# A change to a kernel

A Trainium2 kernel in Tile for eight cores. Each change is traced through the code before it is run; then its result is given, and at the end why.

## The inputs

From the reference program:

~~~python
D_MODEL = 1024
BATCH = 1
SEQ = 1024
DEPTH = 1
CHUNK = 64
Q_BLOCK = 128
PLE_DIM = 256
ROPE_THETA = 10000.0
DA_HEADS = 4
DA_QK_DIM = 64
DA_V_DIM = 128
DA_QK_W = DA_HEADS * 2 * DA_QK_DIM
DA_V_W = DA_HEADS * DA_V_DIM
ML_HEADS = 4
ML_DIM = 128
ML_W = ML_HEADS * ML_DIM
ML_CONV = 4
D_FF = 2816
FF_CONV = 3
EPS = 1e-6
IN_SIZES = (DA_QK_W, DA_QK_W, DA_V_W, 2 * ML_W, ML_W, ML_W, 2 * ML_HEADS, D_MODEL, D_MODEL)
N_IN = DA_QK_W * 2 + DA_V_W + 2 * ML_W + ML_W + ML_W + 2 * ML_HEADS + 2 * D_MODEL
kernel_name = "diffattn_mlstm_gated_hybrid_block"
_first_inputs = setup_float32
_narrow_inputs = setup_float32
~~~

The reference program's inputs, by name, type and shape, before any split over the cores:

~~~text
x: bfloat16 [1, 1024, 1024]
p: bfloat16 [1, 1, 1024, 256]
norm1_g: bfloat16 [1, 1024]
w_in: bfloat16 [1, 1024, 5640]
b_if: bfloat16 [1, 8]
conv_m_w: bfloat16 [1, 4, 1024]
lam_q1: bfloat16 [1, 64]
lam_k1: bfloat16 [1, 64]
lam_q2: bfloat16 [1, 64]
lam_k2: bfloat16 [1, 64]
da_norm_g: bfloat16 [1, 128]
ml_norm_g: bfloat16 [1, 128]
w_ya: bfloat16 [1, 512, 1024]
w_yb: bfloat16 [1, 512, 1024]
w_o: bfloat16 [1, 1024, 1024]
norm2_g: bfloat16 [1, 1024]
w_up: bfloat16 [1, 1024, 5632]
conv_f_w: bfloat16 [1, 3, 2816]
conv_f_b: bfloat16 [1, 2816]
w_down: bfloat16 [1, 2816, 1024]
w_ple: bfloat16 [1, 256, 1024]
w_pg: bfloat16 [1, 1024, 1024]
final_g: bfloat16 [1024]
~~~

## The kernel

This version passes the check below.

~~~python
import math
import numpy as np
import ml_dtypes
from concourse import mybir
import concourse.bass as bass
ACT = mybir.ActivationFunctionType
OP = mybir.AluOpType
AX = mybir.AxisListType
BF = mybir.dt.bfloat16
F32 = mybir.dt.float32
RG = [list(range(8))]
ALL8 = ("core_a", "core_b", "hbm")
EPS = 1e-6
NEG = -1.0e30
def input_shard_spec():
    return {"x": (None, ("core_a", "core_b", "hbm"), None)}
def _bf(a):
    return np.ascontiguousarray(a).astype(ml_dtypes.bfloat16)
def _tables():
    inv = 10000.0 ** (-np.arange(0, 64, 2, dtype=np.float64) / 64)
    ang = np.arange(1024)[None, :] * inv[np.arange(128) % 32][:, None]
    cs = np.concatenate([np.cos(ang), np.sin(ang)], axis=1).astype(np.float32)
    cb = np.zeros((8, 128, 274))
    for c in range(8):
        cb_ = cb[c]
        cb_[:, 273] = 1.0 if c else 0.0
        for p in range(128):
            if p % 64 < 32:
                cb_[p + 32, p] = -1.0
            else:
                cb_[p - 32, p] = 1.0
        s = np.arange(128)[:, None]
        t = np.arange(128)[None, :]
        cb_[:, 128:256] = np.where(s <= t, 0.0, NEG)
        for b in range(8):
            for o in (0, 64):
                cb_[o + b, 256 + b] = NEG
                cb_[o + b, 264 + b] = 1.0
    triu = (np.arange(128)[:, None] <= np.arange(128)[None, :])
    cf = np.concatenate([triu, np.eye(128)], axis=1).astype(np.float32)
    return cs, _bf(cb), cf
def kernel(tc, ins, outs):
    nc = tc.nc
    out = outs[0][0]
    V, S, T, G = nc.vector, nc.scalar, nc.tensor, nc.gpsimd
    SY = nc.sync
    pid = nc.partition_id()
    hid = pid % 4
    kind = pid // 4
    t_cs, t_cb, t_cf = _tables()
    I32 = mybir.dt.int32
    NE = 4
    def bc(ap, shape, axis):
        return ap.unsqueeze(axis).broadcast_to(shape)
    def exchange(dst, src, repeat=None, rearrange=None, stream=None, behind=None):
        kw = dict(stream=stream) if stream is not None else {}
        with tc.collective(replica_groups=RG, shared_outs=[dst], sems=1, **kw) as cc:
            (r,) = cc.sems
            a = dict(repeat=repeat) if repeat else dict(rearrange=rearrange)
            inc = cc.remote_dma_broadcast_einops(dst, src, remote_sem=r, **a)
            if behind:
                send = next(i for i in reversed(nc.cur_bb.bb.instructions) if "RemoteDMABroadcast" in type(i).__name__ or "Trigger" in type(i).__name__)
                with tc.issue_after(send):
                    behind()
            cc.wait_inc(r, inc, acquire=[dst])
    AG = "R p f -> S p R f"
    A2A = "R p S f -> S p R f"
    with (
        tc.tile_pool(name="cst", bufs=1) as cst,
        tc.tile_pool(name="pw", bufs=1) as pw,
    ):
        ms = tc.manual_schedule(engines={mybir.EngineType.SP})
        ms.__enter__()
        s1m = tc.tile_pool(name="s1", bufs=1)
        s1 = s1m.__enter__()
        pms = []
        def psum(name, bufs):
            m = tc.tile_pool(name=name, bufs=bufs, space=bass.MemoryType.PSUM)
            pms.append(m)
            return m.__enter__()
        w1 = s1.tile([128, 8, 128], BF, name="w1")
        w0 = s1.tile([128, 8, 136], BF, name="w0")
        w2 = s1.tile([128, 8, 128], BF, name="w2")
        w3 = s1.tile([128, 8, 128], BF, name="w3")
        cs = s1.tile([128, 2, 1024], F32, name="cs")
        W = {n: s1.tile([128, 8, 128], BF, name="w" + n) for n in ("ga", "gb")}
        pmm = psum("pmm", 3)
        ptr = psum("ptr", 2)
        psm = psum("psm", 1)
        x = ins["x"][0]
        xt = cst.tile([128, 1024], BF, name="xt")
        SY.dma_start(out=xt[:], in_=x)
        ident = cst.tile([128, 128], BF, name="ident")
        SY.dma_start(out=ident[:], in_=nc.inline_tensor(_bf(np.eye(128)), name="c_id")[:])
        g1b = s1.tile([128, 1024], BF, name="g1b")
        SY.dma_start(out=g1b[:], in_=ins["norm1_g"][0].partition_broadcast(128))
        w_in = ins["w_in"][0].rearrange("(k p) n -> p k n", p=128)
        def wload(t, c):
            SY.dma_start(out=t, in_=w_in[:, :, bass.ds(c, 128)])
        base = hid * 128 + kind * 1536
        wload(w1[:], base + 512)
        wload(w0[:, :, 0:128], base + 1024)
        SY.dma_start(out=w0[:, :, 128:136], in_=w_in[:, :, 3584:3592])
        NV = 106
        vrows = s1.tile([NV, 128], BF, name="vrows")
        SY.dma_start(out=vrows[0:66, :], in_=ins["conv_f_w"][0].rearrange("t (c p) -> (t c) p", p=128))
        SY.dma_start(out=vrows[66:88, :], in_=ins["conv_f_b"][0].rearrange("(c p) -> c p", p=128))
        SY.dma_start(out=vrows[88:96, :], in_=ins["norm2_g"][0].rearrange("(c p) -> c p", p=128))
        SY.dma_start(out=vrows[96:100, :], in_=ins["conv_m_w"][0][:, bass.ds(hid * 128, 128)])
        SY.dma_start(out=vrows[100:104, :], in_=ins["conv_m_w"][0][:, bass.ds(hid * 128 + 512, 128)])
        SY.dma_start(out=vrows[104:105, :], in_=ins["da_norm_g"][:, :])
        SY.dma_start(out=vrows[105:106, :], in_=ins["ml_norm_g"][:, :])
        cb = cst.tile([128, 274], BF, name="cb")
        rotm, mmask, mk, flag = cb[:, 0:128], cb[:, 128:256], cb[:, 256:272].rearrange("p (c b) -> p c b", c=2), cb[:, 272:274].bitcast(F32)
        bif = s1.tile([128, 8], BF, name="bif")
        lamt = s1.tile([1, 4, 64], BF, name="lamt")
        cf = s1.tile([128, 256], F32, name="cf")
        triut, idf = cf[:, 0:128], cf[:, 128:256]
        cosk, sink = cs[:, 0, :], cs[:, 1, :]
        onesf = cst.tile([128, 128], F32, name="onesf")
        V.memset(onesf[:], 1.0)
        onesbb = cst.tile([128, 128], BF, name="onesbb")
        V.memset(onesbb[:], 1.0)
        RS = 1.0 / 16
        def rsqrt(y, x, n):
            t = cst.tile([128, 132], F32, name="rsq_t", bufs=1) if n > 4 else cst.tile([128, 4], F32, name="rsq_s", bufs=4)
            t = t[:, 0:n]
            V.tensor_scalar(y.bitcast(I32), x.bitcast(I32), -0.5, 1597463007.0, OP.mult, OP.add)
            for c in (-3.0, -12.0):
                if n == 1:
                    V.scalar_tensor_tensor(t, y, x, y, OP.mult, OP.mult)
                else:
                    V.tensor_tensor(t, y, x, OP.mult)
                    V.tensor_tensor(t, t, y, OP.mult)
                V.scalar_tensor_tensor(y, t, c, y, OP.add, OP.mult)
        junk = s1.tile([128, 1024], BF, name="junk", tag="P0", bufs=2)
        ss = s1.tile([128, 1], F32, name="ss1")
        S.activation(ss[:], onesf[:, 0:1], ACT.Square)
        sb = s1.tile([128, 1], F32, name="sb1")
        S.activation(junk[:, 0:512], xt[:, 0:512], ACT.Square, scale=0.5, accum_out=ss[:])
        V.tensor_tensor_reduce(out=junk[:, 512:1024], in0=xt[:, 512:1024], in1=xt[:, 512:1024], scale=0.25, scalar=256 * EPS, op0=OP.mult, op1=OP.add, accum_out=sb[:])
        hm = s1.tile([128, 1040], BF, name="hm")
        ptx = psm.tile([128, 512], F32, name="sm")
        for k in range(8):
            T.matmul(ptx[:, 2 * k:2 * k + 2], xt[:, k * 128:(k + 1) * 128], ident[:, 126:128], start=True, stop=True)
        V.tensor_tensor(ss[:], ss[:], sb[:], OP.add)
        rs1 = s1.tile([128, 1], F32, name="rs1")
        rsqrt(rs1[:], ss[:], 1)
        hs = s1.tile([128, 1024], BF, name="hs", tag="Wc", bufs=2)
        pt = ptr.tile([128, 8, 128], BF, name="pt")
        hf = s1.tile([128, 256], F32, name="hf", tag="P1", bufs=2)
        S.mul(hf[:], xt[:, 768:1024], rs1[:])
        G.tensor_tensor(hs[:, 768:1024], hf[:], g1b[:, 768:1024], OP.mult)
        for sl in (slice(0, 384), slice(384, 768)):
            V.scalar_tensor_tensor(hs[:, sl], xt[:, sl], rs1[:], g1b[:, sl], OP.mult, OP.mult)
        pt2 = ptr.tile([128, 8, 128], BF, name="pt")
        for k in range(8):
            lastt = T.transpose((pt, pt2)[k // 4][:, k % 4, :], hs[:, k * 128:(k + 1) * 128], ident[:])
        V.tensor_copy(hm[:, 0:512], pt[:, 0:4, :].rearrange("p k t -> p (k t)"))
        lasth = S.copy(hm[:, 512:1024], pt2[:, 0:4, :].rearrange("p k t -> p (k t)"))
        S.copy(hm[:, 1024:1040], ptx[:, 0:16])
        hTx = s1.tile([128, 8, 1040], BF, name="hT")
        hT = hTx[:, :, 0:1024].rearrange("p r (k t) -> p r k t", t=128)
        exchange(hTx[:], hm[:], repeat=AG)
        V.tensor_copy(w2[0:1, 0, 0:2], hm[0:1, 511:513])
        wload(w2[:], base)
        SY.dma_start(out=bif[:], in_=ins["b_if"][0].partition_broadcast(128))
        SY.dma_start(out=cb[:], in_=nc.inline_tensor(t_cb, name="c_cb")[bass.ds(pid, 1)].rearrange("o p f -> (o p) f"))
        SY.dma_start(out=cs[:].rearrange("p a b -> p (a b)"), in_=nc.inline_tensor(t_cs, name="c_cs")[:])
        SY.dma_start(out=cf[:], in_=nc.inline_tensor(t_cf, name="c_cf")[:])
        for n, k in enumerate(("lam_q1", "lam_k1", "lam_q2", "lam_k2")):
            SY.dma_start(out=lamt[:, n, :], in_=ins[k][:, :])
        wload(w3[:], hid * 128 + 3072)
        wload(W["ga"][:], pid * 128 + 3592)
        wload(W["gb"][:], pid * 128 + 4616)
        pp = cst.tile([128, 256], BF, name="pp")
        SY.dma_start(out=pp[:], in_=ins["p"][0, 0][bass.ds(pid * 128, 128), :])
        wy = pw.tile([128, 8, 1024], BF, name="wy")
        G.tensor_copy(wy[0:1, 0, 0:1], hTx[0:1, 0, 0:1])
        SY.dma_start(out=wy[:, 0:4, :], in_=ins["w_ya"][0].rearrange("(k p) n -> p k n", p=128))
        SY.dma_start(out=wy[:, 4:8, :], in_=ins["w_yb"][0].rearrange("(k p) n -> p k n", p=128))
        wo = pw.tile([128, 8, 1024], BF, name="wo")
        SY.dma_start(out=wo[:], in_=ins["w_o"][0].rearrange("(k p) n -> p k n", p=128))
        w_up = ins["w_up"][0].rearrange("(k p) n -> p k n", p=128)
        wff = []
        def ffload(pool, g, tag, after=None):
            u = pool.tile([128, 2, 8, 256], BF, name=f"wu{g}", tag=f"wu{tag}")
            if after is not None:
                G.tensor_copy(u[0:1, 0, 0, 0:1], after[0:1, 0, 0:1])
            SY.dma_start(out=u[:, 0], in_=w_up[:, :, g * 256:(g + 1) * 256])
            SY.dma_start(out=u[:, 1], in_=w_up[:, :, 2816 + g * 256:2816 + (g + 1) * 256])
            d = pool.tile([128, 2, 1024], BF, name=f"wd{g}", tag=f"wd{tag}")
            SY.dma_start(out=d[:], in_=ins["w_down"][0][g * 256:(g + 1) * 256, :].rearrange("(k p) n -> p k n", p=128))
            wff.append((u, d))
        for g in range(NE):
            ffload(pw, g, g)
        fgb = cst.tile([128, 1024], BF, name="fgb")
        SY.dma_start(out=fgb[:], in_=ins["final_g"][:].partition_broadcast(128))
        vec = cst.tile([128, NV], F32, name="vec")
        xT = cst.tile([128, 8, 132], BF, name="xT")
        pt = pmm.tile([128, 8, 128], BF, name="mm")
        with tc.issue_after(lastt.ins):
            for k in range(8):
                T.transpose(pt[:, k, :], xt[:, k * 128:(k + 1) * 128], ident[:])
        with tc.issue_after(lasth.ins):
            S.copy(xT[:, :, 2:130], pt[:])
        def warm(pool):
            p = pool.tile([128, 512], F32, name="mm")
            for _ in range(13):
                T.matmul(p[:], hm[:, 0:128], hm[:, 0:512], start=True, stop=True)
        def vectors(pool, name):
            pv = pool.tile([128, 1024], BF, name=name)
            T.transpose(pv[:, 0:NV], vrows[:], ident[0:NV, 0:NV])
            V.tensor_copy(vec[:], pv[:, 0:NV])
            V.tensor_scalar(xT[:, :, 0:2], hTx[:, bass.ds((pid + 7) % 8, 1), 1024:1040].rearrange("p o (k t) -> p (o k) t", t=2), flag, None, OP.mult)
        def all_tok(k, c):
            return hT[:, 4 * c:4 * c + 4, k, :]
        def proj(pool, name, w, c):
            p = pool.tile([128, 512], F32, name=name)
            for k in range(8):
                T.matmul(p[:], w[:, k, 0:128], all_tok(k, c), start=(k == 0), stop=(k == 7))
            return p
        oX = cst.tile([128, 8, 130], BF, name="oX")
        rX = cst.tile([128, 8, 130], BF, name="rX")
        gst = cst.tile([128, 8, 2, 130], BF, name="gst")
        rgt = cst.tile([128, 8, 2, 130], BF, name="rgt")
        rg = [rgt[:, :, n, :] for n in range(2)]
        V.memset(oX[:, 0, 0:2], 0.0)
        V.memset(gst[:, 0, :, 0:2], 0.0)
        def merge_gates(pmm, lastx):
            for n, w in enumerate((W["ga"], W["gb"])):
                for c in range(2):
                    p = proj(pmm, "mm", w, c)
                    S.activation(gst[:, 4 * c:4 * c + 4, n, 2:130], p[:].rearrange("p (b t) -> p b t", t=128), ACT.Tanh, scale=0.5)
            with tc.issue_after(lastx.ins):
                V.tensor_copy(gst[:, 1:8, :, 0:2], gst[:, 0:7, :, 128:130])
        def attention(psc, pwt, pmm, psm):
            warm(pmm)
            kT = [s1.tile([128, 1028], BF, name=f"kT{m}", tag=f"A{m}") for m in range(2)]
            qT = [s1.tile([128, 1028], BF, name=f"qT{m}", tag=f"B{m}") for m in range(2)]
            for m in range(2):
                o = 64 - 64 * m
                for t, c in ((kT[m], 0), (qT[m], 1)):
                    G.memset(t[o:o + 64, 0:1024], 0.0)
                    G.tensor_copy(t[o:o + 8, 0:1024].rearrange("p (b j i) -> p b j i", j=2, i=64)[:, :, 1 - c, :], mk[o:o + 8, c, :].unsqueeze(2).broadcast_to([8, 8, 64]))
            def rope(ps, dst, c):
                sl = slice(c * 512, (c + 1) * 512)
                zb = s1.tile([128, 512], BF, name="zb", bufs=2)
                S.copy(zb[:], ps[:, 0:512])
                pr = psm.tile([128, 512], F32, name="sm")
                T.matmul(pr[:], rotm, zb[:], start=True, stop=True)
                t1 = s1.tile([128, 512], F32, name="t1", tag="P0", bufs=2)
                t2 = s1.tile([128, 512], F32, name="t2", tag="P1", bufs=2)
                V.tensor_tensor(t1[:], ps[:, 0:512], cosk[:, sl], OP.mult)
                last = V.tensor_tensor(t2[:], pr[:], sink[:, sl], OP.mult)
                for m in range(2):
                    h = slice(64 * m, 64 * m + 64)
                    (V if m else G).tensor_tensor(dst[m][h, sl], t1[h, :], t2[h, :], OP.add)
                return last
            def projq(w, c):
                p = psc.tile([128, 1024], F32, name="sc")
                for k in range(8):
                    T.matmul(p[:, 0:512], w[:, k, 0:128], all_tok(k, c), start=(k == 0), stop=(k == 7))
                return p
            for c in range(2):
                rope(projq(w1, c), kT, c)
                lastr = rope(projq(w2, c), qT, c)
            vA = s1.tile([128, 8, 128], BF, name="vD", tag="SW")
            for h in range(2):
                p = pmm.tile([128, 512], F32, name="mm")
                for t in range(4):
                    for k in range(8):
                        T.matmul(p[:, t * 128:(t + 1) * 128], hT[:, 4 * h + t, k, :], w0[:, k, 0:128], start=(k == 0), stop=(k == 7))
                S.copy(vA[:, 4 * h:4 * h + 4, :], p[:].rearrange("p (t e) -> p t e", t=4))
            gda = s1.tile([128, 1], F32, name="gda")
            lp = s1.tile([1, 2, 64], F32, name="lp")
            with tc.issue_after(lastr.ins):
                V.tensor_tensor(lp[:, 0, :], lamt[:, 0, :], lamt[:, 1, :], OP.mult)
                V.tensor_tensor(lp[:, 1, :], lamt[:, 2, :], lamt[:, 3, :], OP.mult)
            ls = s1.tile([1, 2], F32, name="ls")
            V.tensor_reduce(ls[:], lp[:], AX.X, OP.add)
            le = s1.tile([1, 2], F32, name="le")
            S.activation(le[:], ls[:], ACT.Exp)
            nl = s1.tile([1, 1], F32, name="nl")
            V.tensor_tensor(nl[:], le[:, 1:2], le[:, 0:1], OP.subtract)
            V.tensor_scalar(nl[:], nl[:], -0.2, None, OP.add)
            pl = psm.tile([128, 512], F32, name="sm")
            T.matmul(pl[:, 0:1], onesf[0:1, :], nl[:], start=True, stop=True)
            nlam = s1.tile([128, 1], F32, name="nlam")
            V.tensor_copy(nlam[:], pl[:, 0:1])
            with tc.issue_after(lastr.ins):
                vectors(pwt, "wt")
                V.tensor_scalar(gda[:], vec[:, 104:105], 0.8 * RS, None, OP.mult)
            def da_tile(b, ls, n):
                ext = 128 * (b + 1)
                w = 512 if ext <= 512 else 1024
                ps = []
                nm = s1.tile([128, 2], F32, name="nm", bufs=3)
                Ps = [s1.tile([128, 1024], BF, name=f"P{m}", bufs=2) for m in range(2)]
                for m in range(2):
                    if w == 1024 or m == 0:
                        p = psc.tile([128, 1024], F32, name="sc")
                    o = 0 if w == 1024 else 512 * m
                    for c0 in range(0, ext, 512):
                        c1 = min(ext, c0 + 512)
                        T.matmul(p[:, o + c0:o + c1], qT[m][:, b * 128:(b + 1) * 128], kT[m][:, c0:c1], start=True, stop=True)
                    ps.append(p[:, o:o + ext])
                    if w == 1024:
                        mx = s1.tile([128, 1], F32, name="mx", bufs=3)
                        V.tensor_reduce(mx[:], ps[m], AX.X, OP.max)
                        V.tensor_scalar(nm[:, m:m + 1], mx[:], -0.125, None, OP.mult)
                if w == 512:
                    mx = s1.tile([128, 2], F32, name="mx2", bufs=3)
                    V.tensor_reduce(mx[:], p[:].rearrange("p (m k) -> p m k", m=2)[:, :, 0:ext], AX.X, OP.max)
                    V.tensor_scalar(nm[:], mx[:], -0.125, None, OP.mult)
                for m in range(2):
                    S.activation(Ps[m][:, 0:ext], ps[m], ACT.Exp, bias=nm[:, m:m + 1], scale=0.125, accum_out=ls[:, m, n:n + 1])
                return Ps
            def da_av(b, Ps, ls, n, pO):
                nk = b + 1
                r1 = s1.tile([128, 1], F32, name="r1", bufs=2)
                V.reciprocal(r1[:], ls[:, 1, n:n + 1])
                V.scalar_tensor_tensor(r1[:], ls[:, 0, n:n + 1], nlam[:], r1[:], OP.mult, OP.mult)
                dm = s1.tile([128, 128], BF, name="dm", bufs=2)
                V.tensor_scalar(dm[:], ident[:], r1[:], None, OP.mult)
                WT = s1.tile([128, 8, 128], BF, name="WT", bufs=2)
                for k0 in range(0, nk, 4):
                    w = min(4, nk - k0)
                    pt = pwt.tile([128, 4, 128], F32, name="wt")
                    for j in range(w):
                        kb = slice((k0 + j) * 128, (k0 + j + 1) * 128)
                        T.matmul(pt[:, j, :], Ps[0][:, kb], ident[:], start=True, stop=False)
                        T.matmul(pt[:, j, :], Ps[1][:, kb], dm[:], start=False, stop=True)
                    (V.tensor_copy if k0 else S.copy)(WT[:, k0:k0 + w, :], pt[:, 0:w, :])
                for kb in range(nk):
                    T.matmul(pO, WT[:, kb, :], vA[:, kb, :], start=(kb == 0), stop=(kb == nk - 1))
            def da_square(pO, ss, n):
                sq = s1.tile([128, 128], F32, name="sqda", bufs=2)
                S.activation(sq[:], pO, ACT.Square, scale=1.0 / math.sqrt(128.0), accum_out=ss[:, n:n + 1])
            def da_norm(bs, pO, ss, ls):
                e2 = s1.tile([128, 4], F32, name="e2", bufs=2)
                V.scalar_tensor_tensor(e2[:], ls[:, 0, :], EPS, ls[:, 0, :], OP.mult, OP.mult)
                V.tensor_tensor(ss[:], ss[:], e2[:], OP.add)
                rsqrt(e2[:], ss[:], 4)
                pa = pwt.tile([128, 8, 128], BF, name="wt")
                for h in range(2):
                    ao = s1.tile([128, 2, 128], BF, name="ao", bufs=2)
                    V.tensor_tensor(ao[:], pO[:, 256 * h:256 * h + 256].rearrange("p (n e) -> p n e", n=2), bc(e2[:, 2 * h:2 * h + 2], [128, 2, 128], 2), OP.mult)
                    for n in range(2):
                        T.transpose(pa[:, 2 * h + n, :], ao[:, n, :], ident[:])
                for h in range(2):
                    S.mul(oX[:, bs[h]:bs[h] + 2, 2:130], pa[:, 2 * h:2 * h + 2, :], gda[:])
            with tc.high_priority():
                order = (1, 0, 7, 6, 5, 4, 3, 2)
                prev = None
                for i in range(9):
                    if i < 8:
                        b = order[i]
                        if i % 4 == 0:
                            ls = s1.tile([128, 2, 4], F32, name="ls2", bufs=2)
                        n = i % 4 // 2 * 2 + b % 2
                        cur = b, da_tile(b, ls, n), ls, n
                    if i:
                        c, Ps, lsp, n = prev
                        if i % 4 == 1:
                            pO = psm.tile([128, 512], F32, name="sm")
                            ss = s1.tile([128, 4], F32, name="ssda", bufs=2)
                        da_av(c, Ps, lsp, n, pO[:, n * 128:(n + 1) * 128])
                        da_square(pO[:, n * 128:(n + 1) * 128], ss, n)
                        if i % 4 == 0:
                            da_norm((order[i - 3], order[i - 1]), pO, ss, lsp)
                    prev = cur
                lastx = V.tensor_copy(oX[:, 1:8, 0:2], oX[:, 0:7, 128:130])
            merge_gates(pmm, lastx)
        def mlstm(psc, ptr, pmm, psm):
            def scb():
                return psc.tile([128, 512], F32, name="sc")
            warm(pmm)
            zk = s1.tile([128, 1028], BF, name="zk", tag="A0")
            zq = s1.tile([128, 1028], BF, name="zq", tag="A1")
            V.memset(zk[:, 0:3], 0.0)
            V.memset(zq[:, 0:3], 0.0)
            vA = s1.tile([128, 8, 130], BF, name="vA")
            V.memset(vA[:, :, 128:130], 1.0)
            gl = s1.tile([128, 8, 8], F32, name="gl")
            for t0 in range(0, 8, 3):
                n = min(8, t0 + 3) - t0
                p = pmm.tile([128, 512], F32, name="mm")
                for t in range(n):
                    for k in range(8):
                        T.matmul(p[:, t * 136:(t + 1) * 136], hT[:, t0 + t, k, :], w0[:, k, :], start=(k == 0), stop=(k == 7))
                pv = p[:, 0:n * 136].rearrange("p (t e) -> p t e", e=136)
                S.copy(vA[:, t0:t0 + n, 0:128], pv[:, :, 0:128])
                lastg = V.tensor_tensor(gl[:, t0:t0 + n, :], pv[:, :, 128:136], bc(bif[:], [128, n, 8], 1), OP.add)
            with tc.issue_after(lastg.ins):
                vectors(ptr, "pt")
                gmlh = s1.tile([128, 1], F32, name="gmlh")
                V.tensor_scalar(gmlh[:], vec[:, 105:106], 0.5, None, OP.mult)
                dg = s1.tile([128, 8, 128], BF, name="dg")
                for t in range(8):
                    V.tensor_scalar(dg[:, t, :], ident[:], vec[:, 96 + t:97 + t], None, OP.mult)
            a_sb = s1.tile([128, 8], F32, name="a_sb")
            Wt = s1.tile([128, 8, 128], BF, name="Wt")
            wkb = s1.tile([128, 8], F32, name="wkb")
            dec = s1.tile([128, 8], F32, name="dec")
            wie = s1.tile([128, 2, 8], F32, name="wie")
            gi = s1.tile([128, 8], F32, name="gi")
            gf = s1.tile([128, 8], F32, name="gf")
            with tc.high_priority():
                V.tensor_copy(gi[:], gl[:, :, bass.ds(hid, 1)].rearrange("p t o -> p (t o)"))
                V.tensor_copy(gf[:], gl[:, :, bass.ds(hid + 4, 1)].rearrange("p t o -> p (t o)"))
                na = s1.tile([128, 8], F32, name="na")
                V.scalar_tensor_tensor(na[:], gf[:], -1.0, gf[:], OP.mult, OP.min)
                ex = s1.tile([128, 8], F32, name="ex")
                S.activation(ex[:], na[:], ACT.Exp)
                sp = s1.tile([128, 8], F32, name="sp")
                S.activation(sp[:], ex[:], ACT.Ln, bias=1.0)
                lf = s1.tile([128, 8], F32, name="lf")
                V.scalar_tensor_tensor(lf[:], gf[:], 0.0, sp[:], OP.min, OP.subtract)
                LP = s1.tile([128, 9], F32, name="LP")
                V.memset(LP[:, 0:1], 0.0)
                V.tensor_tensor_scan(LP[:, 1:9], onesf[:, 0:8], lf[:], 0.0, OP.mult, OP.add)
                pb = psm.tile([128, 512], F32, name="sm")
                T.matmul(pb[:, 0:8], triut, lf[:], start=True, stop=False)
                T.matmul(pb[:, 0:8], onesf[:], LP[:, 0:8], start=False, stop=True)
                V.tensor_tensor(a_sb[:], gi[:], pb[:, 0:8], OP.subtract)
                Bs = s1.tile([128, 8], F32, name="Bs")
                V.tensor_copy(Bs[:], pb[:, 0:8])
                pr = psm.tile([128, 512], F32, name="sm")
                T.matmul(pr[0:8, 0:128], a_sb[:], idf, start=True, stop=True)
                T.matmul(pr[0:8, 128:256], Bs[:], idf, start=True, stop=True)
                ab8 = s1.tile([8, 256], F32, name="ab8")
                V.tensor_copy(ab8[:], pr[0:8, 0:256])
                m8 = s1.tile([8, 128], F32, name="m8")
                V.tensor_tensor_scan(m8[:], ab8[:, 0:128], ab8[:, 0:128], 0.0, OP.max, OP.max)
                pr = psm.tile([128, 512], F32, name="sm")
                T.matmul(pr[0:1, 0:8], m8[:, 127:128], idf[0:8, 0:8], start=True, stop=True)
                mc = s1.tile([1, 9], F32, name="mc")
                V.memset(mc[:, 0:1], 0.0)
                V.tensor_tensor_scan(mc[:, 1:9], onesf[0:1, 0:8], pr[0:1, 0:8], 0.0, OP.mult, OP.max)
                pr = psm.tile([128, 512], F32, name="sm")
                T.matmul(pr[0:8, 0:1], mc[:, 0:8], onesf[0:1, 0:1], start=True, stop=True)
                T.matmul(pr[:, 8:17], onesf[0:1, :], mc[:], start=True, stop=True)
                mcb = s1.tile([128, 17], F32, name="mcb")
                V.tensor_copy(mcb[0:8, 9:10], pr[0:8, 0:1])
                V.tensor_copy(mcb[:, 0:9], pr[:, 8:17])
                dk = s1.tile([128, 2, 8], F32, name="dk")
                V.tensor_tensor(dk[:, 0], mcb[:, 0:8], mcb[:, 1:9], OP.subtract)
                V.tensor_tensor(dk[:, 1], a_sb[:], mcb[:, 1:9], OP.subtract)
                S.activation(dec[:], dk[:, 0], ACT.Exp)
                S.activation(wkb[:], dk[:, 1], ACT.Exp)
                mo = s1.tile([8, 128], F32, name="mo")
                V.tensor_scalar(mo[:], m8[:], mcb[0:8, 9:10], None, OP.max)
                mdi = s1.tile([8, 8, 128], F32, name="mdi")
                V.tensor_tensor(mdi[:], bc(mo[:], [8, 8, 128], 1), bc(idf[0:8, 0:8], [8, 8, 128], 2), OP.mult)
                for c in range(2):
                    pM = psm.tile([128, 512], F32, name="sm")
                    T.matmul(pM[:], onesf[0:8, :], mdi[:, 4 * c:4 * c + 4].rearrange("o b i -> o (b i)"), start=True, stop=True)
                    wa = s1.tile([128, 4, 128], F32, name="wa", tag="P0", bufs=2)
                    V.tensor_tensor(wa[:], bc(a_sb[:, 4 * c:4 * c + 4], [128, 4, 128], 2), pM[:].rearrange("p (b i) -> p b i", b=4), OP.subtract)
                    G.tensor_tensor(wa[:], wa[:], bc(mmask, [128, 4, 128], 1), OP.add)
                    S.activation(Wt[:, 4 * c:4 * c + 4], wa[:], ACT.Exp)
                u = s1.tile([8, 2, 128], F32, name="u8")
                V.tensor_scalar(u[:, 0], mo[:], mcb[0:8, 9:10], -1.0, OP.subtract, OP.mult)
                V.scalar_tensor_tensor(u[:, 1], mo[:], -1.0, ab8[:, 128:256], OP.mult, OP.subtract)
                V.tensor_scalar(u[:, 1], u[:, 1], math.log(4.0 * math.sqrt(128.0)), 40.0, OP.add, OP.min)
                S.activation(u[:], u[:], ACT.Exp)
                pr = psm.tile([128, 512], F32, name="sm")
                for q in range(2):
                    T.matmul(pr[:, 8 * q:8 * q + 8], u[:, q, :], idf[0:8, 0:8], start=True, stop=True)
                V.tensor_copy(wie[:].rearrange("p a b -> p (a b)"), pr[:, 0:16])
            kc = s1.tile([128, 1024], BF, name="kc", tag="g1b")
            qc = s1.tile([128, 1028], BF, name="qc", tag="B0")
            for z, w in ((zk, w1), (zq, w2)):
                for c in range(2):
                    p = proj(pmm, "mm", w, c)
                    S.copy(z[:, 3 + c * 512:515 + c * 512], p[:])
            for z, y, o in ((zk, kc, 4), (zq, qc, 0)):
                for c in range(2):
                    p = pmm.tile([128, 512], F32, name="mm")
                    for t in range(4):
                        T.matmul(p[:], dg[:, o + t, :], z[:, c * 512 + t:c * 512 + t + 512], start=(t == 0), stop=(t == 3))
                    tk = s1.tile([128, 512], BF, name="tk", bufs=2)
                    S.activation(tk[:], p[:], ACT.Tanh, scale=0.5)
                    V.scalar_tensor_tensor(y[:, c * 512:(c + 1) * 512], tk[:], 1.0, p[:], OP.add, OP.mult)
            so = s1.tile([128, 1028], BF, name="so", tag="B1")[:, 0:1024].rearrange("p (b t) -> p b t", t=128)
            for c in range(2):
                p = proj(pmm, "mm", w3, c)
                to = s1.tile([128, 512], BF, name="tk", bufs=2)
                S.activation(to[:], p[:], ACT.Tanh, scale=0.5)
                V.tensor_scalar(so[:, 4 * c:4 * c + 4].rearrange("p b i -> p (b i)"), to[:], 1.0, gmlh[:], OP.add, OP.mult)
            KW = s1.tile([128, 1024], BF, name="KW", tag="Wc", bufs=2).rearrange("p (b t) -> p b t", t=128)
            SW = s1.tile([128, 8, 128], BF, name="SW", tag="SW")
            hh = s1.tile([128, 8, 132], F32, name="hh")
            Cb = s1.tile([128, 8, 130], BF, name="Cb")
            V.memset(Cb[:, 0, :], 0.0)
            with tc.high_priority():
                pKT = ptr.tile([128, 8, 128], BF, name="pt")
                for b in range(8):
                    T.transpose(pKT[:, b, :], kc[:, b * 128:(b + 1) * 128], ident[:])
                V.tensor_tensor(KW, pKT[:], bc(wkb[:], [128, 8, 128], 2), OP.mult)
                for c in range(2):
                    pS = scb()
                    for b in range(4):
                        o = (4 * c + b) * 128
                        T.matmul(pS[:, b * 128:(b + 1) * 128], kc[:, o:o + 128], qc[:, o:o + 128], start=True, stop=True)
                    V.tensor_tensor(SW[:, 4 * c:4 * c + 4], pS[:].rearrange("p (b i) -> p b i", b=4), Wt[:, 4 * c:4 * c + 4], OP.mult)
                prev = None
                for b0 in range(0, 7, 3):
                    pc = scb()
                    for b in range(b0, min(7, b0 + 3)):
                        o = (b - b0) * 129
                        T.matmul(pc[:, o:o + 129], KW[:, b, :], vA[:, b, 0:129], start=True, stop=True)
                        C = s1.tile([128, 129], F32, name="C", bufs=3)
                        if prev is None:
                            V.tensor_copy(C[:], pc[:, o:o + 129])
                        else:
                            V.scalar_tensor_tensor(C[:], prev[:], dec[:, b:b + 1], pc[:, o:o + 129], OP.mult, OP.add)
                        S.copy(Cb[:, b + 1, 0:129], C[:])
                        prev = C
                for c in range(2):
                    bs = slice(4 * c, 4 * c + 4)
                    mv = s1.tile([128, 4, 2], F32, name="mv", bufs=2)
                    for b in range(4 * c, 4 * c + 4):
                        pi = scb()
                        T.matmul(pi[:, 0:129], SW[:, b, :], vA[:, b, 0:129], start=True, stop=True)
                        T.matmul(pi[:, 129:258], qc[:, b * 128:(b + 1) * 128], Cb[:, b, 0:129], start=True, stop=True)
                        et = s1.tile([128, 129], F32, name="et", bufs=2)
                        S.mul(et[:], pi[:, 129:258], wie[:, 0, b:b + 1])
                        V.tensor_tensor(hh[:, b, 0:129], et[:], pi[:, 0:129], OP.add)
                        st = s1.tile([128, 6], F32, name="st", bufs=2)
                        V.bn_stats(st[:], hh[:, b, 0:128])
                        V.bn_aggr(mv[:, b % 4, :], st[:])
                    D = s1.tile([128, 4], F32, name="D", bufs=2)
                    den = hh[:, bs, 128]
                    V.scalar_tensor_tensor(D[:], den, -1.0, den, OP.mult, OP.max)
                    V.tensor_tensor(D[:], D[:], wie[:, 1, bs], OP.max)
                    D2 = s1.tile([128, 4], F32, name="D2", bufs=2)
                    V.scalar_tensor_tensor(D2[:], D[:], EPS, D[:], OP.mult, OP.mult)
                    V.tensor_tensor(D2[:], mv[:, :, 1], D2[:], OP.add)
                    V.tensor_scalar(D2[:], D2[:], 256.0, None, OP.mult)
                    rsqrt(D[:], D2[:], 4)
                    ph = ptr.tile([128, 8, 128], BF, name="pt")
                    for b in range(4):
                        hmn = s1.tile([128, 128], BF, name="hmn", bufs=2)
                        V.tensor_scalar(hmn[:], hh[:, 4 * c + b, 0:128], mv[:, b, 0:1], D[:, b:b + 1], OP.subtract, OP.mult)
                        T.transpose(ph[:, b, :], hmn[:], ident[:])
                    V.tensor_tensor(oX[:, bs, 2:130], ph[:, 0:4, :], so[:, bs], OP.mult)
                lastx = V.tensor_copy(oX[:, 1:8, 0:2], oX[:, 0:7, 128:130])
            merge_gates(pmm, lastx)
        for m in reversed(pms):
            m.__exit__(None, None, None)
        pms.clear()
        E = mybir.EngineType
        for arm in tc.Switch({e: kind for e in (E.PE, E.Activation, E.DVE, E.Pool)}, 2):
            if arm == 0:
                attention(psum("psc", 2), psum("pwt", 2), psum("pmm", 1), psum("psm", 1))
            else:
                mlstm(psum("qsc", 3), psum("qtr", 1), psum("qmm", 2), psum("qsm", 1))
            for m in reversed(pms):
                m.__exit__(None, None, None)
            pms.clear()
        exchange(rX[:], oX[:], rearrange=A2A, stream="m")
        exchange(rgt[:].rearrange("p r n f -> p r (n f)"), gst[:].rearrange("p s n f -> p s (n f)"), rearrange=A2A, stream="g")
        s1m.__exit__(None, None, None)
        with (
            tc.tile_pool(name="late", bufs=1, reuse_waits="tile") as late,
            tc.tile_pool(name="pb", bufs=6, space=bass.MemoryType.PSUM) as pb,
            tc.tile_pool(name="pd", bufs=2, space=bass.MemoryType.PSUM) as pd,
        ):
            NL = 9
            for g in range(NE, NL):
                ffload(late, g, g, rgt[:, :, 0, :] if g == NE + 2 else None)
            wple = late.tile([128, 2, 1024], BF, name="wple")
            SY.dma_start(out=wple[:], in_=ins["w_ple"][0].rearrange("(k p) n -> p k n", p=128))
            def bank():
                return pb.tile([128, 512], F32, name="b")
            def dbank():
                return pd.tile([128, 512], F32, name="d")
            def w130(t):
                return t[:, 0:390].rearrange("p (d t) -> p d t", t=130)
            dsl = [(0, 3), (3, 6), (6, 8)]
            ys = []
            for h0 in (0, 4):
                bs = []
                for lo, hi in dsl:
                    b = bank()
                    for d in range(lo, hi):
                        for h in range(4):
                            T.matmul(b[:, (d - lo) * 130:(d - lo + 1) * 130], wy[:, h0 + h, d * 128:(d + 1) * 128], rX[:, h0 + h, :], start=(h == 0), stop=(h == 3))
                    bs.append(b)
                ys.append(bs)
            pT = cst.tile([128, 2, 128], BF, name="pT")
            ph = pd.tile([128, 1024], BF, name="d")
            for k in range(2):
                T.transpose(ph[:, k * 128:(k + 1) * 128], pp[:, k * 128:(k + 1) * 128], ident[:])
            S.copy(pT[:].rearrange("p k t -> p (k t)"), ph[:, 0:256])
            mg = late.tile([128, 8, 130], BF, name="mg")
            for i, (lo, hi) in enumerate(dsl):
                m1 = late.tile([128, 3, 130], BF, name="m1", bufs=2)
                m2 = late.tile([128, 3, 130], BF, name="m2", bufs=2)
                n = hi - lo
                V.scalar_tensor_tensor(m1[:, 0:n], rg[0][:, lo:hi, :], 1.0, w130(ys[0][i])[:, 0:n], OP.add, OP.mult)
                V.scalar_tensor_tensor(m2[:, 0:n], rg[1][:, lo:hi, :], 1.0, w130(ys[1][i])[:, 0:n], OP.add, OP.mult)
                V.tensor_tensor(mg[:, lo:hi, :], m1[:, 0:n], m2[:, 0:n], OP.add)
            wpg = pw.tile([128, 8, 1024], BF, name="wpg", tag="wy")
            SY.dma_start(out=wpg[:], in_=ins["w_pg"][0].rearrange("(k p) n -> p k n", p=128))
            ob = [dbank(), dbank(), bank()]
            for d in range(8):
                for k in range(8):
                    T.matmul(ob[d // 3][:, (d % 3) * 130:(d % 3) * 130 + 130], wo[:, k, d * 128:(d + 1) * 128], mg[:, k, :], start=(k == 0), stop=(k == 7))
            x1 = late.tile([128, 8, 132], F32, name="x1")
            x1b = late.tile([128, 8, 132], BF, name="x1b")
            sqs = late.tile([128, 8, 130], BF, name="sqs")
            for i, (lo, hi) in enumerate(dsl):
                n = hi - lo
                V.scalar_tensor_tensor(x1[:, lo:hi, 0:130], w130(ob[i])[:, 0:n], 0.5, xT[:, lo:hi, 0:130], OP.mult, OP.add)
                V.tensor_tensor(x1b[:, lo:hi, 0:130], x1[:, lo:hi, 0:130], bc(vec[:, 88 + lo:88 + hi], [128, n, 130], 2), OP.mult)
                S.activation(sqs[:, lo:hi, :], x1[:, lo:hi, 0:130], ACT.Square, scale=1.0 / 32)
            pss = bank()
            for k in range(8):
                T.matmul(pss[:, 0:130], onesbb[:], sqs[:, k, :], start=(k == 0), stop=(k == 7))
            rsb = late.tile([128, 132], F32, name="rsb")
            se = late.tile([128, 130], F32, name="se")
            V.tensor_scalar(se[:], pss[:, 0:130], EPS, 256.0, OP.add, OP.mult)
            rsqrt(rsb[:, 0:130], se[:], 130)
            def two(ap):
                return ap[:, 2:130]
            rs2 = late.tile([128, 128], BF, name="rs2")
            V.tensor_copy(rs2[:], two(rsb[:]))
            dn = [dbank(), dbank()]
            def up(g):
                wu, wd = wff[g]
                pa = bank()
                pg_ = bank()
                for t in range(2):
                    for k in range(8):
                        T.matmul(pa[:, t * 130:(t + 1) * 130], wu[:, 0, k, t * 128:(t + 1) * 128], x1b[:, k, 0:130], start=(k == 0), stop=(k == 7))
                for t in range(2):
                    for k in range(8):
                        T.matmul(pg_[:, t * 128:(t + 1) * 128], wu[:, 1, k, t * 128:(t + 1) * 128], two(x1b[:, k, :]), start=(k == 0), stop=(k == 7))
                ab = late.tile([128, 2, 132], BF, name="ab", bufs=3)
                V.tensor_tensor(ab[:, :, 0:130], pa[:, 0:260].rearrange("p (t n) -> p t n", t=2), bc(rsb[:, 0:130], [128, 2, 130], 1), OP.mult)
                cv = late.tile([128, 2, 128], BF, name="cv", bufs=3)
                for t in range(2):
                    f = 2 * g + t
                    av = ab[:, t, :]
                    V.tensor_scalar(cv[:, t], av[:, 0:128], vec[:, f:f + 1], vec[:, 66 + f:67 + f], OP.mult, OP.add)
                    V.scalar_tensor_tensor(cv[:, t], av[:, 1:129], vec[:, 22 + f:23 + f], cv[:, t], OP.mult, OP.add)
                    V.scalar_tensor_tensor(cv[:, t], av[:, 2:130], vec[:, 44 + f:45 + f], cv[:, t], OP.mult, OP.add)
                ge = late.tile([128, 2, 128], BF, name="ge", bufs=3)
                S.activation(ge[:].rearrange("p t n -> p (t n)"), cv[:].rearrange("p t n -> p (t n)"), ACT.Gelu_apprx_tanh)
                gr = late.tile([128, 2, 128], F32, name="gr", bufs=3)
                V.tensor_tensor(gr[:], pg_[:, 0:256].rearrange("p (t n) -> p t n", t=2), bc(rs2[:], [128, 2, 128], 1), OP.mult)
                ff = late.tile([128, 2, 128], BF, name="ff", bufs=3)
                G.tensor_tensor(ff[:], ge[:], gr[:], OP.mult)
                return g, wd, ff
            def down(g, wd, ff):
                for t in range(2):
                    for d in range(8):
                        T.matmul(dn[d // 4][:, (d % 4) * 128:(d % 4 + 1) * 128], wd[:, t, d * 128:(d + 1) * 128], ff[:, t, :], start=(g == 0 and t == 0 and d % 4 == 0), stop=(g == 10 and t == 1 and d % 4 == 3))
            pend = []
            for g in range(11):
                pend.append(up(g))
                if len(pend) > 2:
                    down(*pend.pop(0))
                    if len(wff) < 11:
                        ffload(pw if g - 2 < NE else late, len(wff), g - 2)
            pl_ = [bank(), bank()]
            for d in range(8):
                for k in range(2):
                    T.matmul(pl_[d // 4][:, (d % 4) * 128:(d % 4 + 1) * 128], wple[:, k, d * 128:(d + 1) * 128], pT[:, k, :], start=(k == 0), stop=(k == 1))
            for a in pend:
                down(*a)
            x2 = late.tile([128, 8, 128], F32, name="x2")
            x2b = late.tile([128, 8, 128], BF, name="x2b")
            x1v = x1[:, :, 2:130]
            for c in range(2):
                dsl_ = slice(4 * c, 4 * c + 4)
                V.tensor_tensor(x2[:, dsl_], dn[c][:].rearrange("p (d i) -> p d i", d=4), x1v[:, dsl_], OP.add)
                S.copy(x2b[:, dsl_], x2[:, dsl_])
            x3b = late.tile([128, 8, 130], BF, name="x3b", tag="mg")[:, :, 0:128]
            sq3 = late.tile([128, 8, 130], BF, name="sq3", tag="sqs")[:, :, 0:128]
            ptf = pb.tile([128, 1024], BF, name="b")
            pgs = [bank(), bank()]
            for c in range(2):
                for d in range(4 * c, 4 * c + 4):
                    for k in range(8):
                        T.matmul(pgs[c][:, (d % 4) * 128:(d % 4 + 1) * 128], wpg[:, k, d * 128:(d + 1) * 128], x2b[:, k, :], start=(k == 0), stop=(k == 7))
            pss = bank()
            for c in range(2):
                dsl_ = slice(4 * c, 4 * c + 4)
                tp = late.tile([128, 512], BF, name="tp", bufs=2)
                S.activation(tp[:], pgs[c][:], ACT.Tanh, scale=0.5)
                u3 = late.tile([128, 512], F32, name="u3", bufs=1)
                V.scalar_tensor_tensor(u3[:], tp[:], 1.0, pl_[c][:], OP.add, OP.mult)
                V.scalar_tensor_tensor(x3b[:, dsl_], u3[:].rearrange("p (d t) -> p d t", d=4), 0.5, x2[:, dsl_], OP.mult, OP.add)
                S.activation(sq3[:, dsl_], x3b[:, dsl_], ACT.Square, scale=1.0 / 32)
                for d in range(4 * c, 4 * c + 4):
                    T.transpose(ptf[:, d * 128:(d + 1) * 128], x3b[:, d, :], ident[:])
                for d in range(4 * c, 4 * c + 4):
                    T.matmul(pss[:, 0:1], sq3[:, d, :], onesbb[:, 0:1], start=(d == 0), stop=(d == 7))
            sf = late.tile([128, 1], F32, name="sf")
            V.tensor_scalar(sf[:], pss[:, 0:1], EPS, 256.0, OP.add, OP.mult)
            rf = late.tile([128, 1], F32, name="rf")
            rsqrt(rf[:], sf[:], 1)
            r6 = pw.tile([128, 8, 1024], BF, name="r6", tag="wo")
            for c in range(2):
                o = late.tile([128, 512], BF, name="o", bufs=2)
                V.scalar_tensor_tensor(o[:], ptf[:, c * 512:(c + 1) * 512], rf[:], fgb[:, c * 512:(c + 1) * 512], OP.mult, OP.mult)
                exchange(r6[:, :, c * 512:(c + 1) * 512], o[:], repeat=AG)
                ov = out.rearrange("(r i) d -> i r d", i=128)
                for s in range(2):
                    (SY if s else S).dma_start(out=ov[64 * s:64 * s + 64, :, c * 512:(c + 1) * 512], in_=r6[64 * s:64 * s + 64, :, c * 512:(c + 1) * 512])
        ms.__exit__(None, None, None)
~~~

## The check

Each version is built for the chip and then run in the instruction-level simulator with its race detector on. The run must end, and the outputs must be finite and agree with the reference within bounds. A version can fail by a data race, a semaphore race, a deadlock, NaN or inf, wrong values, a read of memory that it has not written, or a refusal by the build. The simulator fills memory that was never written with NaN and refuses most reads of bytes that still belong to an earlier tile. Tile gives a tile its slot at its first write; tiles of one tag take their slots in the order in which the code first writes them, while other ready work may be reordered; a deadlock over slots is found when the kernel is built. The race detector takes semaphore waits and drains, with what follows from them, as order. Queue order serves between TensorE's matmuls and transposes, except in the row-tile case below; on another engine it does not order a compute instruction's write after an earlier compute instruction's read, whatever the distance. It also counts as data races, when nothing orders them, two engines on one PSUM bank and 32-partition quadrant, reads included; two matmuls from different row tiles of one tiling mode into one bank and quadrant; and two Pool instructions in which different Q7 cores both read or both write the same 16 partitions, the cores being counted from each operand's start partition. A wait on an engine's compute instruction covers its earlier compute instructions. Most reads of SBUF or PSUM bytes last written under another tensor's name are refused, padding included.

## Change 1, to the kernel above

~~~diff
--- before.py
+++ after.py
@@ -1,3 +1,4 @@
+from concourse.libnrt import PhysicalAddress, get_dma_mask_from_physical, logical_to_physical_core_id
 import math
 import numpy as np
 import ml_dtypes
@@ -705,11 +706,26 @@
             rf = late.tile([128, 1], F32, name="rf")
             rsqrt(rf[:], sf[:], 1)
             r6 = pw.tile([128, 8, 1024], BF, name="r6", tag="wo")
+            os_ = []
             for c in range(2):
                 o = late.tile([128, 512], BF, name="o", bufs=2)
                 V.scalar_tensor_tensor(o[:], ptf[:, c * 512:(c + 1) * 512], rf[:], fgb[:, c * 512:(c + 1) * 512], OP.mult, OP.mult)
-                exchange(r6[:, :, c * 512:(c + 1) * 512], o[:], repeat=AG)
-                ov = out.rearrange("(r i) d -> i r d", i=128)
+                os_.append(o)
+            with tc.collective(replica_groups=RG, shared_outs=[r6[:]], sems=2) as cc:
+                for arm in tc.SwitchCoreId([mybir.EngineType.Pool], n=256):
+                    lg, node = arm.logical, arm.node_id_4
+                    first = lg - lg % 8
+                    phys = [logical_to_physical_core_id(first + r, node, trn_type="TRN2") for r in range(8)]
+                    to = PhysicalAddress.from_phys(phys[0], node_id=node)
+                    mask = get_dma_mask_from_physical(phys[lg % 8], phys[0])
+                    for c in range(2):
+                        cc.remote_dma(r6[:, lg % 8, c * 512:(c + 1) * 512], os_[c][:], remote_sem=cc.sems[c], pid=to.pnc, routing_id=to.rid, dma_engine_mask=mask)
+                    if lg == first:
+                        total = sum(bin(get_dma_mask_from_physical(p, phys[0])).count("1") for p in phys)
+                        for c in range(2):
+                            cc.wait_inc(cc.sems[c], total, acquire=[r6[:, :, c * 512:(c + 1) * 512]])
+            ov = out.rearrange("(r i) d -> i r d", i=128)
+            for c in range(2):
                 for s in range(2):
                     (SY if s else S).dma_start(out=ov[64 * s:64 * s + 64, :, c * 512:(c + 1) * 512], in_=r6[64 * s:64 * s + 64, :, c * 512:(c + 1) * 512])
         ms.__exit__(None, None, None)
~~~

### Trace

1. Hunks in order.
   - The import adds `PhysicalAddress`, `get_dma_mask_from_physical` and `logical_to_physical_core_id`. It touches no buffer.
   - Before the loop, `os_ = []` is added. The loop over c keeps `o` (tag `o`, bufs=2, [128, 512] bf16) and the `V.scalar_tensor_tensor` that writes it. The `exchange(r6..., o[:], repeat=AG)` call is removed and `os_.append(o)` is added.
   - A new `tc.collective` has `shared_outs=[r6[:]]` and `sems=2`. Inside is a `tc.SwitchCoreId` on Pool with n=256. Each arm issues two `cc.remote_dma` calls into `r6[:, lg % 8, half]`. Only under `if lg == first` are there two `cc.wait_inc` calls.
   - `ov` moves out of the loop, and a second loop over c and s holds the four output DMAs. Their addresses and engines are unchanged.

2. The `o` tiles. At c=0, `o` takes slot 0 and is written by V; at c=1, slot 1. Both must live until the collective has sent them. Could the second `o` wait on the release of the first? With `bufs=2` there are two slots and two tiles, so neither waits on the other. No slot cycle arises here. The values are the same as before: `ptf` half c times `rf` times `fgb` half c.

3. The indices. `lg % 8` runs 0..7 and `c * 512` is 0 or 512. For lg=0 the destination is `r6[:, 0, 0:512]` and `r6[:, 0, 512:1024]`; for lg=3 it is `r6[:, 3, ...]`; for lg=7, `r6[:, 7, ...]`. Each slice is [128, 512] bf16, matching `os_[c][:]`. Eight senders with two halves each cover all of [128, 8, 1024] exactly once. Row r holds core r's 128 tokens, which matches `out.rearrange("(r i) d -> i r d", i=128)`. The layout is right wherever the data lands.

4. Where the data lands. The removed call was `remote_dma_broadcast_einops(dst, src, ..., repeat="R p f -> S p R f")`, which gave every receiver S all eight rows R. In the new lines `first = lg - lg % 8`, so for lg=0, 3 and 7, `first` is 0. `to = PhysicalAddress.from_phys(phys[0], node_id=node)` then names core 0 in all eight arms. Core 0 receives 16 writes: 8 senders times 2 halves. Cores 1 to 7 receive none. No other line writes `r6`.

5. The semaphores. On the receiver, `sems[0]` gets the c=0 sends and `sems[1]` the c=1 sends. `total` sums the bits of each sender's mask to `phys[0]`, the same mask function each sender uses with `phys[lg % 8], phys[0]`. Can a wait be met by the wrong half? The two halves have separate semaphores, and each wait asks for the sum over all eight senders, so a partial arrival cannot reach it if each engine in a mask adds one. What one engine adds in `remote_dma` is inside the builder and is left out. Cores 1 to 7 have no wait, and nothing increments their semaphores by these sends. No printed line makes a core wait for a count that is never sent.

6. The slot of `r6`. `r6 = pw.tile([128, 8, 1024], BF, name="r6", tag="wo")` in pool `pw` with bufs=1 shares its one slot with `wo`. `wo` was filled by `SY.dma_start(out=wo[:], ...)` on every core and was last read by the `ob` matmuls. Could a remote write arrive while core 0 still reads `wo`? `shared_outs=[r6[:]]` names the destination to the collective, as the old call did; the ready signal itself lies in the builder. The `wo` reads are also upstream of each core's own `x1`, `dn`, `x2`, `x3b` and `o`. No deadlock follows from the slot: `wo` has no reader after the `ob` matmuls.

7. The output reads. The lines `(SY if s else S).dma_start(out=ov[64 * s:64 * s + 64, ...], in_=r6[64 * s:64 * s + 64, :, c * 512:(c + 1) * 512])` stand outside the switch and are under no condition. All eight cores execute all four.
   - On core 0, the acquiring waits in its arm cover both halves, so the bytes are fresh.
   - On core 3, trip c=0, s=0 reads `r6[0:64, :, 0:512]`. By step 4 the question is who wrote those bytes under the name `r6`. Core 3's arm writes core 0's SBUF, not its own. The last local write of that slot is the `w_o` load under the name `wo`.
   - The check refuses most reads of bytes last written under another tensor's name. The same holds for cores 1, 2 and 4 to 7.

8. Could something exempt those cores? A condition on the output DMA would, and there is none. A `memset` of `r6` would, and there is none. A second broadcast from core 0 would, and there is none. Even if only core 0's output were compared, the reads on the other cores still run. Without the refusal, those cores would store weight bytes as output.

9. Build legality. `o` and `r6` are SBUF operands, so no PSUM reaches the DMA. The Trainium skill's DMA page takes an SBUF operand's partitions from dim 0, and `r6[:, lg % 8, ...]` steps partitions only there. 256 arms with few instructions each add code but no SBUF; no tile grows. How `SwitchCoreId`, `remote_dma` and a wait present in only some arms are checked at build is not printed, so a refusal there remains possible but unsupported.

10. Weighing. The stale read on cores 1 to 7 is certain on every schedule, since those cores never receive a byte of `r6` yet read all of it. An unseen rule of the collective (a build refusal, or a semaphore complaint over waits only in one arm) could come sooner, but no printed line supports it. Wrong values would be the form only if the stale read went unnoticed. The forecast is a refused read of another tile's bytes at the output DMA on a core other than the first.

Verdict before the run: it reads memory that it has not written, or goes out of bounds (chance of passing: 13 in 100).

### Result

The version read memory that it had not written, or went out of bounds.

~~~text
concourse.bass_interp.WorkerFailure: Worker process crashed during simulation: 5 (exit code 1)
Worker 5 raised RuntimeError: Attempt to read data for sbuf tensor r6_2504 (id: 331) accessed memory that's potentially conflicting with
- wo_221 (line 183, id: 34)
~~~

## Why change 1 failed

Another version passed the same check. Against the failing version:

~~~diff
--- before.py
+++ after.py
@@ -725,7 +725,9 @@
                         for c in range(2):
                             cc.wait_inc(cc.sems[c], total, acquire=[r6[:, :, c * 512:(c + 1) * 512]])
             ov = out.rearrange("(r i) d -> i r d", i=128)
-            for c in range(2):
-                for s in range(2):
-                    (SY if s else S).dma_start(out=ov[64 * s:64 * s + 64, :, c * 512:(c + 1) * 512], in_=r6[64 * s:64 * s + 64, :, c * 512:(c + 1) * 512])
+            for arm in tc.Switch({mybir.EngineType.SP: pid}, 8):
+                if arm == 0:
+                    for c in range(2):
+                        for s in range(2):
+                            SY.dma_start(out=ov[64 * s:64 * s + 64, :, c * 512:(c + 1) * 512], in_=r6[64 * s:64 * s + 64, :, c * 512:(c + 1) * 512])
         ms.__exit__(None, None, None)
~~~

The removed call, `exchange(r6[...], o[:], repeat=AG)`, was a push in which each core sent its `o` to all eight receivers. Every core therefore had all eight rows of a half of `r6` before that half's output DMAs.

The new arms compute `first = lg - lg % 8` and aim every send at `PhysicalAddress.from_phys(phys[0], node_id=node)`. For lg 0 to 7 that is core 0, which gets 8 senders × 2 halves = 16 writes. Cores 1 to 7 get none, and no other line writes `r6`.

The loop `for c in range(2): for s in range(2):` still ran on every core, and its four DMAs read all of `r6`. That tile has `tag="wo"` in pool `pw` with bufs=1, so on those cores its bytes were last written by the `w_o` load under the name `wo`. The message names this pair, `r6_2504` and `wo_221`, on worker 5. The deciding rule is the check's refusal of bytes last written under another tensor's name.

`tc.Switch({mybir.EngineType.SP: pid}, 8)` with `if arm == 0:` leaves only core 0's reads, the ones its announced counts guard. That cures the stale read. Why core 0's store alone satisfies the output comparison is not printed.

On a chip, not run, cores 1 to 7 would likewise receive no `r6` data and store leftover slot bytes, the weights of `w_o`, as output.

The trace in hindsight. Step 7, resting on step 4's destination, decided it: seven cores read an `r6` that only core 0 receives. The 16 writes, the [128, 512] slices and the four unguarded DMAs recount correctly. One sentence is false: step 5's "Cores 1 to 7 have no wait" holds only for the arrival counts, inside their arms, since their output reads stand after the join and wait there for the largest total announced. The verdict does not rest on it. Steps 5, 6 and 9 leaned partly on left-out builder lines: what one engine adds, the ready signal, and the checks on `SwitchCoreId`. The result shows that the build accepted the kernel, and the near version's pass shows that its unchanged send and count lines satisfy the check. The counts are announced only in the arms with `lg == first`, one in every eight; the join pads the other arms up to the largest total, so the reads on cores 1 to 7 were let through without any data having arrived.

To carry over. When a push to every core is narrowed to one receiver, check that every later read of the destination is confined to that receiver, especially where the tile reuses another tile's slot.
